# A change to a kernel

A Trainium2 kernel in raw Bass. Each change is traced through the code before it is run; then its result is given, and at the end why.

## The inputs

From the reference program:

~~~python
D_MODEL = 1024
BATCH = 1
SEQ = 256
DEPTH = 2
DEC_BATCH = 1
DEC_SEQ = 64
PAST_LEN = 512
CHUNK = 64
Q_BLOCK = 128
RET_HEADS = 4
RET_DK = D_MODEL // 16
RET_DV = 2 * RET_DK
DIFF_HEADS = 4
DIFF_DH = D_MODEL // 16
DIFF_DV = 2 * DIFF_DH
D_FF = ((8 * D_MODEL // 3 + 255) // 256) * 256
ROPE_THETA = 10000.0
EPS = 1e-6
N_SUB = 3
RET_QK_W = RET_HEADS * RET_DK
RET_V_W = RET_HEADS * RET_DV
DIFF_QK_W = DIFF_HEADS * 2 * DIFF_DH
DIFF_V_W = DIFF_HEADS * DIFF_DV
IN_SIZES = (RET_QK_W, RET_QK_W, RET_V_W, RET_V_W, DIFF_QK_W, DIFF_QK_W, DIFF_V_W)
D_IN = sum(IN_SIZES)
MIX_W = RET_V_W + DIFF_V_W
kernel_name = "hybrid_retention_diffattn_streaming_step"
_drawn_inputs = setup_inputs
def setup_inputs(seed: int = 0) -> dict:
    key = jax.random.key(seed)
    ks = jax.random.split(key, 20)
    f32 = jnp.float32
    nrm = lambda k, shp, s: jax.random.normal(k, shp, f32) * s
    return {
        "x_prompt": nrm(ks[0], (BATCH, SEQ, D_MODEL), 1.0),
        "x_sample": nrm(ks[1], (DEC_BATCH, DEC_SEQ, D_MODEL), 1.0),
        "cache_k": nrm(ks[2], (DEPTH, DEC_BATCH, PAST_LEN, DIFF_HEADS, 2, DIFF_DH), 1.0),
        "cache_v": nrm(ks[3], (DEPTH, DEC_BATCH, PAST_LEN, DIFF_HEADS, DIFF_DV), 1.0),
        "state_ret": nrm(ks[4], (DEPTH, DEC_BATCH, RET_HEADS, RET_DK, RET_DV), 0.5),
        "c_prompt": nrm(ks[5], (BATCH, D_MODEL), 1.0),
        "c_sample": nrm(ks[6], (DEC_BATCH, D_MODEL), 1.0),
        "w_ada": nrm(ks[7], (DEPTH, D_MODEL, N_SUB * 3 * D_MODEL), 0.5 * D_MODEL ** -0.5),
        "b_ada": nrm(ks[8], (DEPTH, N_SUB * 3 * D_MODEL), 0.01),
        "g_norm": 1.0 + nrm(ks[9], (DEPTH, N_SUB, D_MODEL), 0.01),
        "w_ff_up": nrm(ks[10], (DEPTH, 2, D_MODEL, 2 * D_FF), D_MODEL ** -0.5),
        "w_ff_down": nrm(ks[11], (DEPTH, 2, D_FF, D_MODEL), D_FF ** -0.5),
        "w_in": nrm(ks[12], (DEPTH, D_MODEL, D_IN), D_MODEL ** -0.5),
        "w_out": nrm(ks[13], (DEPTH, MIX_W, D_MODEL), MIX_W ** -0.5),
        "g_qk": 1.0 + nrm(ks[14], (DEPTH, 2, DIFF_DH), 0.01),
        "w_lambda": nrm(ks[15], (DEPTH, 4, DIFF_DH), 0.1),
        "g_sub": 1.0 + nrm(ks[16], (DEPTH, DIFF_DV), 0.01),
    }
def setup_inputs(seed=0):
    import zlib
    import numpy as np
    out = dict(_drawn_inputs(seed))
    spreads = {}
    factors = {'g_norm': 4.153, 'g_qk': 5.415, 'w_lambda': 8.0, 'g_sub': 23.549, 'cache_k': 8.0}
    for name, (base, spread) in spreads.items():
        noise = np.random.default_rng([zlib.crc32(name.encode()), seed]).standard_normal(out[name].shape)
        drawn = base * np.exp(spread * noise) if base else spread * noise
        out[name] = __import__('jax').numpy.asarray(drawn.astype(out[name].dtype))
    for name, factor in factors.items():
        out[name] = (out[name] * factor).astype(out[name].dtype)
    return out
~~~

## The kernel

This version passes the check below. Parts that the changes do not touch are left out, as marked.

~~~python
from contextlib import ExitStack
import concourse.bass as bass
from concourse import mybir
import numpy as np
F32 = mybir.dt.float32
F32R = mybir.dt.float32r
ALU = mybir.AluOpType
ACT = mybir.ActivationFunctionType
AX = mybir.AxisListType
P = 128
EPS = 1e-6
CHUNK = 64
PAST = 512
DEPTH = 2
D = 1024
SEQ = 256
DEC = 64
TOK = SEQ + DEC
TOKS = TOK + 2
KB = D // P
D_FF = 2816
FB = D_FF // P
HEADS = 4
DH = 64
DV = 128
ROWS = [P, P, DEC]
COLS = [512, 512, 256]
TILE0 = [0, P, SEQ]
GROUPS = [(0, SEQ), (SEQ, TOK)]
UP, DOWN, IN, OUT = FB, KB, 12, 4
S_UP1, S_DOWN1, S_IN, S_OUT = 0, UP, UP + DOWN, UP + DOWN + IN
S_UP2 = S_OUT + OUT
S_DOWN2 = S_UP2 + UP
STEPS = S_DOWN2 + DOWN
W_STD = 8 * P
W_DOWN = FB // 2 * P
W_POOL_UP, W_POOL_DOWN = 4 * P, W_DOWN - P
POOL_STEPS = UP + DOWN - 2
KINDS = 9
RING = 6
BATCH = 2
ADA_GROUPS = [(0, 0), (0, 1)] + [(0, k) for k in range(2, 9)] + [(1, k) for k in range(9)]
FIRST_GROUPS = 2
FFN_GROUPS = {(0, 0): range(2, 8), (0, 1): range(8, 12), (1, 0): range(12, 17), (1, 1): range(17, 18)}
LAST_PAIRS = 3
def ada_steps(l, f):
# ... lines 47 to 53 stand in the diff
    return [b for b, step in ada_steps(l, f).items() if step == i]
def selects_at(l, f, i):
    return [b // 4 for b, step in ada_steps(l, f).items() if b % 4 == 3 and step + 2 == i]
def copies_at(l, f, i):
    return [b // 4 for b, step in ada_steps(l, f).items() if b % 4 == 3 and step == i]
RQK, RV, RG, DQ, DK, DVAL = range(6)
IN_ORDER = [DK, DQ, DVAL, RQK, RV, RG]
TURN_AT = [10, 12, 14, 16, 17, 18, 19, 22, 24, 26, 38, 39, 42]
K_TILES, Q_TILES = (0, 1, 2), (1, 2, 0)
TURNS = len(TURN_AT)
MIX_ORDER = [(1, 1), (2, 1), (0, 1), (0, 0), (1, 0), (2, 0)]
MIX_BANK = [5, 6, 7, 0, 1, 2]
OUT_BANK = [4, 6, 0, 2]
T_ID, T_SEL = 0, 128
T_DC, T_DS, T_RC, T_RS = 136, 328, 520, 904
T_RET, T_QDEC, T_KDEC, T_CDEC = 1288, 2312, 2440, 2452
T_ALL = 2456
NEG = -1e30
def shape_tables():
    t = np.zeros((P, T_ALL), np.float32)
    t[:, T_ID:T_ID + P] = np.eye(P)
    for j in range(4):
        for g in range(2):
            t[32 * j + g, T_SEL + 4 * g + j] = 1.0
    ret_freq = (1.0 / (np.float32(10000.0) ** np.linspace(0.0, 1.0, 32, dtype=np.float32))).astype(np.float32)
    rope_freq = (1.0 / (np.float32(10000.0) ** (np.arange(0, 64, 2, dtype=np.float32) / 64))).astype(np.float32)
    g = np.log1p(-np.exp2(-5.0 - np.arange(HEADS)))
    for tile in range(3):
        pos = (np.arange(P) % DEC + PAST if tile == 2 else np.arange(P) + tile * P).astype(np.float32)
        a = (pos[:, None] * rope_freq[None, :]).astype(np.float64)
        t[:, T_DC + 64 * tile:T_DC + 64 * tile + 64] = np.concatenate([np.cos(a), np.cos(a)], 1)
        t[:, T_DS + 64 * tile:T_DS + 64 * tile + 64] = np.concatenate([-np.sin(a), np.sin(a)], 1)
        a = (pos[:, None] * ret_freq[None, :]).astype(np.float64)
        c = np.repeat(np.cos(a), 2, 1)
        s = np.stack([-np.sin(a), np.sin(a)], -1).reshape(P, 64)
        for part, f in enumerate((1.0, DH ** -0.5)):
            o = 128 * tile + 64 * part
            t[:, T_RC + o:T_RC + o + 64] = c * f
            t[:, T_RS + o:T_RS + o + 64] = s * f
        if tile == 2:
            for o in (T_RC + 256, T_RS + 256):
                t[DEC:, o:o + 64] = t[DEC:, o + 64:o + 128]
    j, i = np.arange(P)[:, None], np.arange(256)[None, :]
    for h in range(HEADS):
        t[:, T_RET + 256 * h:T_RET + 256 * h + 256] = np.where(i >= j, np.exp(g[h] * np.maximum(i - j, 0)), 0.0)
        a, rows = h // 2, slice(64 * (h % 2), 64 * (h % 2) + 64)
        t[rows, T_QDEC + 64 * a:T_QDEC + 64 * a + 64] = np.exp(g[h] * (np.arange(64) + 1.0))[None, :]
        t[rows, T_CDEC + a] = np.exp(CHUNK * g[h])
        for tile in range(3):
            last = SEQ - 1 - tile * P if tile < 2 else DEC - 1
            t[:, T_KDEC + 4 * tile + h] = np.exp(g[h] * (last - np.arange(P))) if tile < 2 else \
                np.exp(g[h] * (last - np.arange(P) % DEC))
    return t
def layer_tables():
    t = np.zeros((DEPTH, 4), np.float32)
    for l in range(DEPTH):
        init = 0.8 - 0.6 * np.exp(-0.3 * l)
        t[l, :2] = init, (1.0 - init) * np.sqrt(DV)
    return t
def encoder(nc, x_prompt, x_sample, cache_k, cache_v, state_ret, c_prompt, c_sample, w_ada, b_ada, g_norm,
            w_ff_up, w_ff_down, w_in, w_out, g_qk, w_lambda, g_sub, tables, layer_consts,
            y_prompt, y_sample, k_prompt, v_prompt, s_prompt, k_sample, v_sample, s_sample):
    up_d = w_ff_up.rearrange("l f (k p) n -> l f p k n", p=P)
    down_d = w_ff_down.rearrange("l f (k p) n -> l f p k n", p=P)
    ada_d = w_ada.rearrange("l (k p) n -> l p k n", p=P)
    in_d = w_in.rearrange("l (k p) n -> l p k n", p=P)
    out_d = w_out.rearrange("l (k p) n -> l p k n", p=P)
    ck_d = cache_k[:, 0].rearrange("l (t p) h c d -> l p t (h c d)", p=P)
    cv_d = cache_v[:, 0].rearrange("l (t p) h d -> l p t (h d)", p=P)
# ... lines 123 to 129 left out
    with ExitStack() as ctx:
# ... lines 131 to 218 left out
        step_done = sem("step_done")
# ... lines 220 to 222 left out
        ada_used = sem("ada_used")
# ... lines 224 to 281 left out
        def wait_apart(eng, which, value):
            eng.wait_ge(which, value)
            eng.sem_inc(passed, 1)
# ... lines 285 to 295 left out
        def half_cols(s):
            s %= STEPS
            return W_DOWN if S_DOWN1 <= s < S_IN or s >= S_DOWN2 else W_STD
        def pool_count(l, f, p):
            return POOL_STEPS + (l * 2 + f) * POOL_STEPS + p - 1
        def pool_cols(s):
            s %= STEPS
            if S_DOWN1 <= s < S_IN or s >= S_DOWN2:
                return W_POOL_DOWN
            return W_POOL_UP if S_UP1 + 2 <= s < S_DOWN1 or s >= S_UP2 + 2 else 0
# ... lines 306 to 320 left out
            t, half = MIX_ORDER[m]
            blocks = buf[:, 4 * half:4 * half + 4, :]
            return halves(blocks) if (t, half) == (2, 0) else blocks[:, :, TILE0[t]:TILE0[t] + ROWS[t]]
        DIFF_TILES, DIFF_BANK = (1, 2, 0), (6, 6, 7)
        UNITS = ((1, (0, 1)), (1, (2, 3)), (2, (0, 1)), (2, (2, 3)), (0, (0, 1, 2, 3)))
        NU = len(UNITS)
        SCORE_BANK, TURN_BANK, OWN_BANK = 3, 5, 7
        RET_BANK = (0, 1, 2)
        def turn_bank(n):
            return 6 + n % 2 if n < 10 else TURN_BANK
        def head_sums(n, rows):
            o = 48 + 4 * (n % 4)
            return small[0:rows, o:o + HEADS]
        def unit_keys(n):
            qt = UNITS[n][0]
            return (qt + 1) * P if qt < 2 else PAST
        def prob_tile(n):
            qt, heads = UNITS[n]
            w = 512 if qt < 2 else PAST + DEC
            o = probs_at + (n % 2) * 2 * (PAST + DEC)
            return arena[:, o:o + 2 * w].rearrange("p (c k) -> p c k", c=2)
        def head_probs(n, j):
            w = unit_keys(n)
            return prob_tile(n)[:, :, j * w:(j + 1) * w] if UNITS[n][0] < 2 else prob_tile(n)
        def unit_cols(n, what):
            nv = 2 * len(UNITS[n][1]) if UNITS[n][0] < 2 else 2
            o = {"max": 0, "bias": 8, "sum": 16, "own_max": 24, "own_sum": 26, "rec": 28, "ratio": 32}[what]
            nv = {"rec": nv // 2, "ratio": nv // 2}.get(what, nv)
            return unit_s[:, n % 2, o:o + nv]
        @block.sync
        def _(sp):
            for dst, src in ((tab[:, 0:T_DC], tables[:, 0:T_DC]), (c_rows[0:8, :], c_prompt.rearrange("b (k p) -> (b k) p", p=P)),
                             (c_rows[8:16, :], c_sample.rearrange("b (k p) -> (b k) p", p=P))):
                sp.dma_start(dst, src).then_inc(const_landed, 16)
            for l in range(DEPTH):
                sp.dma_start(param_rows[0:72, l, :], b_ada[l].rearrange("(r p) -> r p", p=P)).then_inc(bias_landed, 16)
                sp.dma_start(param_rows[72:96, l, :], g_norm[l].rearrange("s (k p) -> (s k) p", p=P)).then_inc(bias_landed, 16)
            for t in range(3):
                src = x_prompt[0, t * P:(t + 1) * P, :] if t < 2 else x_sample[0]
                sp.dma_start(x_nat[0:ROWS[t], t, :], src).then_inc(x_landed, 16)
            def load(l, s, j, parts):
                if 2 <= s < S_IN + 2 or s >= S_UP2 + 2:
                    f, p = (0, s - S_UP1) if s < S_IN + 2 else (1, s - S_UP2)
                    wait_apart(sp, pool_lo_ready, pool_count(l, f, p - 2) + 2 * j)
                nn = l * (STEPS // 2) + s // 2 + j
                wait_apart(sp, lo_ready, 4 * nn + 2 * (s % 2) + 2)
                if S_IN + 2 <= s < S_OUT + 2:
                    wait_apart(sp, sample_done, l * IN + s - 2 - S_IN + 1)
                for dst, src in parts:
                    sp.dma_start(raw[s % 2][:, dst[0]:dst[1]].rearrange("p (k c) -> p k c", k=dst[2]), src)\
                        .then_inc(raw_landed[s % 2], 16)
            def up_parts(l, f, i):
                return [((hf * W_STD, (hf + 1) * W_STD, KB), up_d[l, f, :, :, bass.ds(hf * D_FF + i * P, P)])
                        for hf in range(2)]
            def load_up(l, f, s, i, j):
                load(l, s, j, up_parts(l, f, i))
            def load_down(l, f, s, m, j):
                load(l, s, j, [((hf * W_DOWN, (hf + 1) * W_DOWN, FB // 2),
                                down_d[l, f, :, hf * (FB // 2):(hf + 1) * (FB // 2), bass.ds(m * P, P)])
                               for hf in range(2)])
            def load_unit(n):
                if n >= 8 * FIRST_GROUPS:
                    before = n - RING if n - RING >= 8 * FIRST_GROUPS else n % RING
                    sp.wait_ge(ada_used, before + 1)
                layer, kind = ADA_GROUPS[n // 8]
                sp.dma_start(ada_slot(n)[:], ada_d[layer, :, n % 8, kind * D:(kind + 1) * D]).then_inc(ada_land(n)[0], 16)
            def load_ffn(l, f, s0):
                for i in range(2, UP + DOWN):
                    if i < UP:
                        load_up(l, f, s0 + i, i, 0)
# ... lines 391 to 396 stand in the diff
                for v in range(2):
                    if f == 0:
                        load_in(l, v)
                    elif l < DEPTH - 1:
                        load(l, STEPS + v, 0, up_parts(DEPTH - 1, 0, v))
            def load_in(l, i):
                cb, kh = IN_ORDER[i // 2], i % 2
                load(l, S_IN + i, 0, [((hf * W_STD, (hf + 1) * W_STD, 2),
                                       in_d[l, :, 4 * kh + 2 * hf:4 * kh + 2 * hf + 2, cb * 512:cb * 512 + 512])
                                      for hf in range(2)])
            for n in range(8 * FIRST_GROUPS):
                load_unit(n)
                if n in (7, 11):
                    load(0, S_UP1 + n // 11, 0, up_parts(0, 0, n // 11))
            for l in range(DEPTH):
                wait_apart(sp, param_used, l + 1)
                for dst, src in (
                        (lam_rows[:], w_lambda[l].rearrange("a b -> (a b)").partition_broadcast(P)),
                        (gqk_rows[:], g_qk[l].rearrange("a b -> (a b)").partition_broadcast(P)),
                        (gsub_rows[:], g_sub[l].partition_broadcast(P)),
                        (layer_c[:], layer_consts[l].partition_broadcast(P))):
                    sp.dma_start(dst, src).then_inc(param_landed, 16)
                if l < 1:
                    sp.dma_start(tab[:, T_DC:], tables[:, T_DC:]).then_inc(tab_landed, 16)
                load_ffn(l, 0, S_UP1)
                for i in (2, 3):
                    load_in(l, i)
                wait_apart(sp, mod_turned, FFN_GROUPS[l, 0][-1] + 1)
                sp.wait_ge(step_done, l * STEPS + S_IN + 2)
                sp.dma_start(scratch, ck_d[l]).then_inc(cache_landed, 16)
                for i in range(4, IN):
                    load_in(l, i)
                    if i == 5:
                        for t in range(4):
                            sp.dma_start(cache_val[t][:], cv_d[l][:, t, :]).then_inc(values_landed, 16)
                        sp.dma_start(state_in[:], st_d[l]).then_inc(state_landed, 16)
                for i in range(OUT):
                    load(l, S_OUT + i, 0, [((hf * W_STD, (hf + 1) * W_STD, 4),
                                            out_d[l, :, 4 * hf:4 * hf + 4, i * 256:i * 256 + 256])
                                           for hf in range(2)])
                for i in range(2):
                    load_up(l, 1, S_UP2 + i, i, 0)
                load_ffn(l, 1, S_UP2)
        @block.tensor
        def _(pe):
            pe.sem_inc(step_done, 2)
            pe.wait_ge(const_landed, 48)
            pe.transpose(ps[:, 7, 0:16], c_rows[:], ident[0:16, 0:16]).then_inc(c_turned, 1)
            pe.wait_ge(x_landed, 48)
            for t in range(3):
                for kb in range(KB):
                    mm = pe.transpose(ps[:, 2 * t + kb // 4, (kb % 4) * P:(kb % 4) * P + ROWS[t]],
                                      x_nat[0:ROWS[t], t, kb * P:(kb + 1) * P], ident[0:ROWS[t], 0:ROWS[t]])
                mm.then_inc(x_turned, 1)
            def sum_squares(n, tail):
                pe.wait_ge(sq_used, n + KB - tail)
                mm = pe.matmul(ps[:, 6, 0:TOK], ones[:], std[:], start=True, stop=(tail == 0))
                for kb in range(KB - tail, KB):
                    pe.wait_ge(sq_ready, n + kb + 1)
                    mm = pe.matmul(ps[:, 6, 0:TOK], ones[:], t_buf[:, kb % 2, :], start=False, stop=(kb == KB - 1))\
                        .then_inc(sq_used, 1)
                if not tail:
                    mm.then_inc(sum_done, 1)
            def stay_busy():
                for _ in range(15):
                    pe.matmul(ps[:, 7, P:2 * P], ones[:], ident, start=True, stop=True)
            def three(out, hi, lo, mhi, mlo, start, stop):
                pe.matmul(out, hi, mhi, start=start, stop=False)
                pe.matmul(out, hi, mlo, start=False, stop=False)
                return pe.matmul(out, lo, mhi, start=False, stop=stop)
            def half_ready(l, s, j, hf):
                nn = l * (STEPS // 2) + s // 2 + j
                pe.wait_ge(lo_ready, 4 * nn + 2 * (s % 2) + 5 + hf)
                if hf == 1 and pool_cols(s):
                    f = 0 if s < S_IN else 1
                    wait_apart(pe, pool_lo_ready, pool_count(l, f, s - (S_UP1, S_UP2)[f]) + 2 * j)
            def banks(l, s, j):
                nn = l * (STEPS // 2) + s // 2 + j
# ... lines 475 to 500 left out
            def up_step(l, s, j, between=None):
# ... lines 502 to 513 left out
                mm.then_inc(step_done, 1)
            def first_up_step(l, s, n, sq0):
# ... lines 516 to 532 left out
                mm.then_inc(step_done, 1)
            def down_step(l, s, j, f, first, between=None):
# ... lines 535 to 546 left out
                mm.then_inc(step_done, 1)
            def ffn(l, f, s0):
# ... lines 549 to 554 left out
                if f == 0:
                    late = pairs_at(l, f, UP + DOWN)
                    for b in late[:2]:
                        ada_pair(b)
                    sum_squares((l * 3 + 1) * KB, 2)
                    ada_pair(late[2])
# ... lines 561 to 583 left out
            def in_sample(l, i):
                s, cb, kh = S_IN + i, i // 2, i % 2
                nn = l * (STEPS // 2) + s // 2
# ... lines 587 to 599 left out
            def in_step(l, i, between):
                s, cb, kh = S_IN + i, i // 2, i % 2
# ... lines 602 to 604 left out
                elif kh == 0 and cb < 3:
                    wait_apart(pe, banks_free, l * STEPS + s + (cb == 1))
# ... lines 607 to 631 left out
                mm.then_inc(step_done, 1)
                if cb == 0:
                    in_sample(l, i)
            def scores(l, n):
# ... lines 636 to 638 left out
                else:
                    wait_apart(pe, banks_free, l * STEPS + S_IN + 6)
# ... lines 641 to 643 left out
                for j, h in enumerate(heads):
# ... lines 645 to 654 left out
            def own_scores(l, n):
# ... lines 656 to 659 left out
                for c in range(2):
                    cs = slice(c * DH, (c + 1) * DH)
                    for j, h in enumerate(UNITS[n][1]):
# ... lines 663 to 680 left out
            def weigh(l, n):
# ... lines 682 to 690 left out
                if qt < 2:
                    for j, h in enumerate(heads):
# ... lines 693 to 696 left out
                else:
                    u = n - 2
                    for i in range(5):
                        keys = slice(0, P) if i < 4 else slice(u * DEC, (u + 1) * DEC)
                        for j, h in enumerate(heads):
# ... lines 702 to 776 left out
            def out_half(l, i, hf):
# ... lines 778 to 786 left out
                if hf == 0:
                    mm.then_inc(step_done, 1)
# ... lines 789 to 824 left out
            for l in range(DEPTH):
# ... lines 826 to 848 left out
                ffn(l, 1, S_UP2)
# ... lines 850 to 857 left out
        def _(act):
# ... lines 859 to 869 left out
            def split(l, s, j=0):
                nn = l * (STEPS // 2) + s // 2 + j
                w = half_cols(s)
                act.wait_ge(raw_landed[s % 2], 32 * nn + 32)
                act.wait_ge(step_done, 2 * nn + s % 2 + 1)
                for hf in range(2):
                    act.activation(w_hi[s % 2][:, hf * w:(hf + 1) * w], raw[s % 2][:, hf * w:(hf + 1) * w],
                                   ACT.Copy).then_inc(hi_ready, 1)
# ... lines 878 to 896 left out
            split(0, 0)
            split(0, 1)
            copy_rows(1)
            def norm_heads(l):
                std_of(l * 3 + 1)
                copy_rows(FFN_GROUPS[l, 0][-1])
                for kb in range(KB):
                    act.wait_ge(hf_ready, l * KB + kb + 1)
                    for g, (a, b) in enumerate(GROUPS):
# ... lines 906 to 908 left out
            def scale_head(n, kb):
                act.wait_ge(x_ready, n * KB + kb + 1)
                for g, (a, b) in enumerate(GROUPS):
# ... lines 912 to 920 left out
            def silu_up(l, s, j, f, i):
                n = l * 2 * FB + f * FB + i
                act.wait_ge(a_ready, n + 1)
                for g, (a, b) in enumerate(GROUPS):
# ... lines 925 to 937 left out
            def ffn(l, f, s0):
                for i in range(UP):
                    silu_up(l, s0 + i, 0, f, i)
                    split(l, s0 + i + 2)
# ... lines 942 to 948 left out
                for m in range(DOWN):
                    if m == DOWN - 1:
                        tail_blocks(l, f, m)
                    if f == 0 or m < 6 or l < DEPTH - 1:
                        split(l, s0 + UP + m + 2)
# ... lines 954 to 969 left out
            for l in range(DEPTH):
# ... lines 971 to 978 left out
                def exps(n):
                    qt, heads = UNITS[n]
                    act.wait_ge(max_ready, l * NU + n + 1)
                    bank, keys = SCORE_BANK, unit_keys(n)
                    for c in range(2):
                        for j in range(len(heads) if qt < 2 else 1):
                            v = c * len(heads) + j if qt < 2 else c
                            bias = unit_cols(n, "bias")[:, v:v + 1]
                            last = act.activation(head_probs(n, j)[:, c, 0:keys], ps[:, bank + c, j * keys:(j + 1) * keys],
                                                  ACT.Exp, bias=bias, scale=DH ** -0.5,
                                                  accum_out=unit_cols(n, "sum")[:, v:v + 1])
                        if qt == 2:
                            last = act.activation(prob_tile(n)[:, c, PAST:PAST + DEC],
                                                  ps[:, OWN_BANK, c * DEC:(c + 1) * DEC], ACT.Exp,
                                                  bias=bias, scale=DH ** -0.5, accum_out=unit_cols(n, "own_sum")[:, c:c + 1])
                    last.then_inc(exp_ready, 1)
                def head_square(n, rows, bank, cols):
                    act.wait_ge(var_ready, l * 12 + 6 + n - (1 if n else 0))
                    return act.activation(nat_b[0:rows, n % 2, 0:cols], ps[0:rows, bank, 0:cols], ACT.Square)
                def diff_square(i):
                    act.wait_ge(diff_done, l * 3 + i + 1)
                    head_square(i, P, DIFF_BANK[i], 512 if i != 1 else 256).then_inc(diff_sq, 1)
                def ret_square(t):
                    act.wait_ge(ret_done, l * 3 + t + 1)
                    head_square(3 + t, P, RET_BANK[t], COLS[t]).then_inc(ret_sq, 1)
                def copy_probs(n):
                    act.wait_ge(p_turned, l * NU + n + 1)
                    last = act.activation(probs_t[:, n % 2, 0:512], ps[:, TURN_BANK, :], ACT.Copy)
                    if UNITS[n][0] == 2:
                        rows = slice((n - 2) * DEC, (n - 1) * DEC)
                        last = act.activation(probs_t[rows, n % 2, 512:640], ps[0:DEC, OWN_BANK, 384:512], ACT.Copy)
                    last.then_inc(p_copied, 1)
                def mix_head(m):
                    t, half = MIX_ORDER[m]
                    act.wait_ge(mix_turned, l * 6 + m + 1)
                    act.activation(mix_dst(m, mix_hi_b), mix_blocks(m), ACT.Copy).then_inc(mix_hi, 1)
                def copy_out(i, dst, done, func=ACT.Copy):
                    for t in (2, 0, 1):
                        if t == 2:
                            act.wait_ge(sample_done, l * IN + i + 1)
                        elif t == 0:
                            act.wait_ge(step_done, l * STEPS + S_IN + i + 3)
                        act.activation(dst[:, t, 0:COLS[t]], ps[:, t, 0:COLS[t]], func).then_inc(done, 1)
                for i in range(5):
                    for n, q in enumerate(TURN_AT):
                        if q // 4 == i:
                            copy_turned(l, n)
                    split(l, S_IN + i + 2)
                    if i in (1, 3):
                        act.wait_ge(step_done, l * STEPS + S_IN + i + 3)
                        for j, t in enumerate((K_TILES, Q_TILES)[i // 2]):
                            c = i // 2 * 3 + j
                            if c >= 2:
                                act.wait_ge(var_ready, l * 12 + c - 1)
                            if t == 2:
                                act.wait_ge(sample_done, l * IN + i + 1)
                            act.activation(nat_b[:, c % 2, 0:COLS[t]], ps[:, i // 2 * 3 + t, 0:COLS[t]], ACT.Square)\
                                .then_inc(nat_sq, 1)
                act.activation(table_probe[:], eps_col[:], ACT.Exp)
                copy_turned(l, 7)
                copy_out(5, v_nat, copied)
                copy_turned(l, 8)
                split(l, S_IN + 7)
                exps(0)
                copy_turned(l, 9)
                copy_probs(0)
                split(l, S_IN + 8)
                exps(1)
                copy_out(7, rqk_raw, rqk_copied)
                copy_probs(1)
                split(l, S_IN + 9)
                exps(2)
# ... lines 1051 to 1059 stand in the diff
                diff_square(1)
                copy_turned(l, 12)
                exps(4)
                split(l, S_OUT)
                copy_probs(4)
                diff_square(2)
                act.activation(table_probe[:], eps_col[:], ACT.Silu)
                copy_out(11, gate_nat, copied, ACT.Silu)
                mix_head(0)
                mix_head(1)
                ret_square(0)
                ret_square(1)
                mix_head(2)
                ret_square(2)
                split(l, S_OUT + 1)
                ready_sqrt()
                for m in range(3, 6):
                    mix_head(m)
                for i in range(OUT):
                    if i < OUT - 1:
                        split(l, S_OUT + i + 2)
                    for m in (2 * i, 2 * i + 1):
                        n = (l * 3 + 1) * KB + m
                        scale_head(l * 3 + 2, m)
                        act.wait_ge(sq_used, KB + n - 1)
                        act.activation(t_buf[:, m % 2, :], x[:, m, :], ACT.Square).then_inc(sq_ready, 1)
                split(l, S_OUT + OUT + 1)
                std_of(l * 3 + 2)
                ffn(l, 1, S_UP2)
            for t in range(3):
                act.wait_ge(y_turned, t + 1)
                act.activation(x_nat[0:ROWS[t], t, :], ps[0:ROWS[t], 2 * t:2 * t + 2, :].rearrange("p a b -> p (a b)"),
                               ACT.Copy).then_inc(y_copied, 1)
        @block.vector
        def _(dve):
            dve.sem_inc(lo_ready, 4)
            dve.sem_inc(banks_free, 2)
            dve.sem_inc(param_used, 1)
            dve.sem_inc(gf_ready, 2)
            dve.sem_inc(x_ready, KB)
            dve.memset(eps_col[:], D * EPS)
            dve.memset(ones[:], 1.0).then_inc(ones_ready, 1)
            dve.wait_ge(x_copied, 3)
            dve.memset(ps[:, 4:6, 0:256], 0.0).then_inc(acc_cleared, 1)
            def split(l, s, j=0):
                nn = l * (STEPS // 2) + s // 2 + j
                w = half_cols(s)
                for hf in range(2):
                    dve.wait_ge(hi_ready, 4 * nn + 2 * (s % 2) + hf + 1)
                    cols = slice(hf * w, (hf + 1) * w - hf * pool_cols(s))
                    dve.tensor_tensor(w_lo[s % 2][:, cols], raw[s % 2][:, cols], w_hi[s % 2][:, cols], ALU.subtract)\
                        .then_inc(lo_ready, 1)
            def take(group):
                layer, kind = ADA_GROUPS[group]
                sub, what = divmod(kind, 3)
                m = slice(kind * KB, (kind + 1) * KB)
                dve.wait_ge(mod_turned, group + 1)
                dve.tensor_tensor(mod[:, :, m].rearrange("p g (j c) -> p g c j", c=2),
                                  ps[:, 7, 0:16].rearrange("p (c g j) -> p g c j", c=2, g=2),
                                  bias_t[:, layer, m].rearrange("p (j c) -> p c j", c=2).unsqueeze(1)
                                  .to_broadcast([P, 2, 2, 4]), ALU.add).then_inc(mod_taken, 1)
                dve.drain()
                if what == 1:
                    gain = gain_t[:, layer, sub * KB:(sub + 1) * KB].unsqueeze(1).to_broadcast([P, 2, KB])
                    dve.tensor_tensor(mod[:, :, m], mod[:, :, m], gain, ALU.mult)
                    dve.drain()
                elif what == 2 and sub != 1:
                    dve.tensor_scalar(mod[:, :, m], mod[:, :, m], 0.5, None, ALU.mult)
                    dve.drain()
            def rstd_of(n):
# ... lines 1130 to 1132 left out
            def norm(l):
                rstd_of(l * 3 + 1)
                def scaled(kb):
                    for g, (a, b) in enumerate(GROUPS):
# ... lines 1137 to 1140 left out
                for kb in range(KB):
# ... lines 1142 to 1147 left out
                    if kb == 2:
                        split(l, S_IN + 1)
            def scale_tail(n, kb):
                dve.wait_ge(hh_ready, n * KB + kb + 1)
                for g, (a, b) in enumerate(GROUPS):
# ... lines 1153 to 1161 left out
            def gate_up(l, s, j, f, i):
                u, n = s % 2, l * 2 * FB + f * FB + i
                nn = l * (STEPS // 2) + s // 2
                dve.wait_ge(step_done, 2 * nn + u + 3)
# ... lines 1166 to 1171 left out
                for g, (a, b) in enumerate(GROUPS):
# ... lines 1173 to 1175 left out
            def update(l, s, j, bank, sub, m, mj):
                kb = m + mj if not isinstance(mj, int) else m + mj
                for g, (a, b) in enumerate(GROUPS):
# ... lines 1179 to 1183 left out
            def down_evac(l, f, m, j=0):
                s = (S_DOWN1, S_DOWN2)[f] + m
                nn = l * (STEPS // 2) + s // 2 + j
                dve.wait_ge(step_done, 2 * nn + s % 2 + 3)
                update(l, s, j, 2 * (s % 2), 2 * f, m, 2 * j)
                dve.drain().then_inc(banks_free, 1)
            def ffn(l, f, s0):
                scales = f == 1 and l < DEPTH - 1
                for i in range(UP):
                    gate_up(l, s0 + i, 0, f, i)
                    split(l, s0 + i + 2)
# ... lines 1195 to 1200 left out
                for m in range(DOWN):
# ... lines 1202 to 1204 left out
                    if m < 6 or m == 6 and (f == 0 or l < DEPTH - 1) or m == 7 and f == 1 and l < DEPTH - 1:
                        split(l, s0 + UP + m + 2)
# ... lines 1207 to 1268 left out
            split(0, 0)
            split(0, 1)
            take(1)
            dve.sem_inc(mod_scaled, 1)
            for l in range(DEPTH):
# ... lines 1274 to 1281 left out
                def rope(i):
# ... lines 1283 to 1289 left out
                    for j, t in enumerate(tiles):
# ... lines 1291 to 1300 left out
                        else:
                            dve.drain().then_inc(banks_free, 1)
                            split(l, S_IN + i + 3)
# ... lines 1304 to 1309 left out
                def rope_ret(t):
                    dve.wait_ge(rqk_copied, l * 3 + (t + 1) % 3 + 1)
                    for q in range(COLS[t] // 256):
                        src = rqk_raw[:, t, 256 * q:256 * q + 256].rearrange("p (n w) -> p n w", n=HEADS)
                        d = rqk_nat[:, t, 256 * q:256 * q + 256].rearrange("p (n w) -> p n w", n=HEADS)
                        o = 128 * t + 64 * q
                        c4 = tab[:, T_RC + o:T_RC + o + 64].unsqueeze(1).to_broadcast([P, HEADS, DH])
                        s4 = tab[:, T_RS + o:T_RS + o + 64].unsqueeze(1).to_broadcast([P, HEADS, DH])
                        rotate(d, src, s4, None, True, t)
                        dve.tensor_tensor(src, src, c4, ALU.mult)
                    dve.drain()
                    dve.tensor_tensor(rqk_nat[:, t, 0:COLS[t]], rqk_nat[:, t, 0:COLS[t]], rqk_raw[:, t, 0:COLS[t]],
                                      ALU.add).then_inc(nat_ready, 1)
# ... lines 1323 to 1372 left out
                    dve.tensor_tensor(sums, sums, unit_e[:, i, 0:heads], ALU.add).then_inc(var_ready, 1)
                def diff_scale(i):
                    heads = 4 if i != 1 else 2
                    sums = head_sums(i, P)
                    power_back(l * 12 + 7 + i, sums)
                    for h in range(heads):
                        hv = slice(h * DV, (h + 1) * DV)
                        last = dve.scalar_tensor_tensor(q_nat[:, DIFF_TILES[i], hv], ps[:, DIFF_BANK[i], hv],
                                                        sums[:, h:h + 1], gsub_c[:], ALU.mult, ALU.mult)
                    last.then_inc(diff_out, 1)
                def maxima(n):
                    qt, heads = UNITS[n]
                    dve.wait_ge(scored, l * NU + n + 1)
                    bank, keys = SCORE_BANK, unit_keys(n)
                    mx = unit_cols(n, "max")
                    if qt < 2:
                        hidden = ps[0:CHUNK, bank:bank + 2, :].rearrange("p c (h k) -> p c h k", k=keys)[:, :, :, keys - CHUNK:]
                        dve.tensor_scalar(hidden, hidden, NEG, None, ALU.add)
                        dve.drain()
                        dve.tensor_reduce(mx.rearrange("p (c h) -> p c h", c=2),
                                          ps[:, bank:bank + 2, :].rearrange("p c (h k) -> p c h k", k=keys), AX.X, ALU.max)
                    else:
                        own = unit_cols(n, "own_max")
                        dve.tensor_reduce(mx, ps[:, bank:bank + 2, :], AX.X, ALU.max)
                        dve.tensor_reduce(own, ps[:, OWN_BANK, 0:2 * DEC].rearrange("p (c k) -> p c k", c=2), AX.X, ALU.max)
                        dve.drain()
                        dve.tensor_tensor(mx, mx, own, ALU.max)
                    dve.drain()
                    dve.tensor_scalar(unit_cols(n, "bias"), mx, -DH ** -0.5, None, ALU.mult).then_inc(max_ready, 1)
                def combine(n):
                    qt, heads = UNITS[n]
                    dve.wait_ge(exp_ready, l * NU + n + 1)
                    sums, rec, ratio = unit_cols(n, "sum"), unit_cols(n, "rec"), unit_cols(n, "ratio")
                    if qt == 2:
                        dve.tensor_tensor(sums, sums, unit_cols(n, "own_sum"), ALU.add)
                        dve.drain()
                    nv = sums.shape[1] // 2
                    dve.reciprocal(rec, sums[:, nv:2 * nv])
                    e = DIFF_TILES.index(qt)
                    first = heads[0] if qt < 2 else n - 2
                    dve.scalar_tensor_tensor(unit_e[:, e, first:first + nv], sums[:, 0:nv], DV * EPS, sums[:, 0:nv],
                                             ALU.mult, ALU.mult)
                    dve.drain()
                    dve.scalar_tensor_tensor(ratio, sums[:, 0:nv], lam_s[:, 5:6], rec, ALU.mult, ALU.mult)
                    dve.drain()
                    for j in range(nv):
                        pr = head_probs(n, j)
                        last = dve.scalar_tensor_tensor(pr[:, 0, :], pr[:, 1, :], ratio[:, j:j + 1], pr[:, 0, :],
                                                        ALU.mult, ALU.add)
                    last.then_inc(p_ready, 1)
                def mix_tail(m):
                    t, half = MIX_ORDER[m]
                    dve.wait_ge(mix_hi, l * 6 + m + 1)
                    dve.tensor_tensor(mix_dst(m, mix_lo_b), mix_blocks(m), mix_dst(m, mix_hi_b), ALU.subtract)\
                        .then_inc(mix_lo, 1)
                split(l, S_IN + 2)
                take(FFN_GROUPS[l, 0][-1])
                dve.drain().then_inc(banks_free, 1)
                split(l, S_IN + 3)
                rope(1)
                dve.drain().then_inc(banks_free, 1)
                split(l, S_IN + 5)
                rope(3)
                dve.sem_inc(banks_free, IN - 4)
                maxima(0)
                split(l, S_IN + 7)
                combine(0)
                maxima(1)
                split(l, S_IN + 8)
                combine(1)
# ... lines 1443 to 1453 stand in the diff
                split(l, S_IN + 11)
                maxima(4)
                diff_sums(1)
                decay_keys()
                diff_scale(1)
                dve.drain()
                combine(4)
                split(l, S_OUT)
                decay(0)
                diff_sums(2)
                decay(1)
                diff_scale(2)
                dve.drain()
                mix_tail(0)
                mix_tail(1)
                ret_sums(0)
                ret_sums(1)
                mix_tail(2)
                dve.wait_ge(copied, l * 9 + 9)
                ret_scale(0)
                ret_sums(2)
                ret_scale(1)
                split(l, S_OUT + 1)
                ret_scale(2)
                dve.wait_ge(state_done, l + 1)
                dve.tensor_copy(state_out[:, 0, :], ps[:, 3, 0:256])
                for a in range(2):
                    last = dve.scalar_tensor_tensor(state_out[:, 1, a * DV:(a + 1) * DV], state_in[:, a, :],
                                                    tab[:, T_CDEC + a:T_CDEC + a + 1], ps[:, 3, 256 + a * DV:256 + (a + 1) * DV],
                                                    ALU.mult, ALU.add)
                last.then_inc(state_copied, 1)
                for m in range(3, 6):
                    mix_tail(m)
                for i in range(OUT):
                    s = S_OUT + i
                    dve.wait_ge(step_done, l * STEPS + s + 3)
                    for m in range(2):
                        update(l, s, 0, OUT_BANK[i] + m, 1, 2 * i + m, 0)
                    dve.drain().then_inc(banks_free, 1)
                    if i == 0:
                        shift_columns(l * 3 + 2)
                    if i < OUT - 1:
                        split(l, s + 2)
                    scale_tail(l * 3 + 2, 2 * i)
                    scale_tail(l * 3 + 2, 2 * i + 1)
                split(l, S_OUT + OUT + 1)
                rstd_of(l * 3 + 2)
                ffn(l, 1, S_UP2)
        @block.gpsimd
        def _(pool):
            pool.sem_inc(g_ready, 2)
            pool.sem_inc(pool_lo_ready, POOL_STEPS)
            pool.memset(minus_half[:], -0.5).then_inc(minus_half_ready, 1)
            pool.wait_ge(minus_half_ready, 1)
            def split(l, s, j=0):
                nn = l * (STEPS // 2) + s // 2 + j
                w = half_cols(s)
                pool.wait_ge(hi_ready, 4 * nn + 2 * (s % 2) + 2)
                cols = slice(2 * w - pool_cols(s), 2 * w)
                pool.tensor_tensor(w_lo[s % 2][:, cols], raw[s % 2][:, cols], w_hi[s % 2][:, cols], ALU.subtract)\
                    .then_inc(pool_lo_ready, 1)
            def g_tail(l, f, i, j=0):
                pool.wait_ge(gh_ready, l * 2 * FB + f * FB + i + 2 * j + 1)
                pool.tensor_tensor(block_of(g_lo, i + 2 * j), f_buf[:, i % 2, :], block_of(g_hi, i + 2 * j), ALU.subtract)\
                    .then_inc(g_ready, 1)
            def add_squares(n, kb):
                pool.wait_ge(sq_ready, n + kb + 1)
                pool.tensor_tensor(std[:], t_buf[:, kb % 2, :], t_buf[:, 0, :] if kb == 1 else std[:], ALU.add)\
                    .then_inc(sq_used, 2 if kb == 1 else 1)
# ... lines 1523 to 1525 left out
            def ffn(l, f, s0):
                for j in range(UP // 2 - 1):
                    for u in range(2):
                        split(l, s0 + u + 2, j)
                        g_tail(l, f, u, j)
                for i in (UP - 2, UP - 1):
                    split(l, s0 + i + 2)
                    g_tail(l, f, i)
                for m in range(DOWN - 2):
                    split(l, s0 + UP + m + 2)
# ... lines 1536 to 1546 left out
            for l in range(DEPTH):
# ... lines 1548 to 1570 left out
                ffn(l, 1, S_UP2)
# ... lines 1572 to 1581 left out
def kernel(**inputs):
# ... lines 1583 to 1591 left out
    for i, shape in enumerate(_OUTS):
# ... lines 1593 to 1596 left out
~~~

## The check

Each version is built for the chip and then run in the instruction-level simulator with its race detector on. The run must end, and the outputs must be finite and agree with the reference within bounds. A version can fail by a data race, a semaphore race, a deadlock, NaN or inf, wrong values, a read of memory that it has not written, or a refusal by the build. The simulator fills memory that was never written with NaN and refuses most reads of bytes that still belong to an earlier tile.

## Change 1, to the kernel above

~~~diff
--- before.py
+++ after.py
@@ -47,7 +47,8 @@
     groups = FFN_GROUPS[l, f]
     pairs = list(range(groups[0] * 4, groups[-1] * 4 + 4))
     late = LAST_PAIRS if f == 0 else 0
-    steps = {b: 2 + i * (24 if late else 26) // max(len(pairs) - late, 20) for i, b in enumerate(pairs[:len(pairs) - late])}
+    steps = {b: 2 + i // 2 * 2 * (24 if late else 26) // max(len(pairs) - late, 20)
+             for i, b in enumerate(pairs[:len(pairs) - late])}
     steps.update({b: UP + DOWN for b in pairs[len(pairs) - late:]})
     return steps
 def pairs_at(l, f, i):
@@ -391,6 +392,8 @@
                     else:
                         load_down(l, f, s0 + i, i - UP, 0)
                     late = pairs_at(l, f, UP + DOWN)
+                    if f == 1 and i == 2:
+                        wait_apart(sp, step_done, l * STEPS + S_UP2 + 2)
                     for b in pairs_at(l, f, i) + ([late[i - UP - DOWN + 3]] if late and i >= UP + DOWN - 3 else []):
                         load_unit(2 * b)
                         load_unit(2 * b + 1)
@@ -1051,9 +1054,9 @@
                 diff_square(0)
                 copy_probs(2)
                 split(l, S_IN + 10)
-                exps(3)
                 copy_turned(l, 10)
                 copy_turned(l, 11)
+                exps(3)
                 copy_out(9, rv_nat, copied)
                 copy_probs(3)
                 split(l, S_IN + 11)
@@ -1443,11 +1446,11 @@
                 maxima(2)
                 split(l, S_IN + 9)
                 combine(2)
+                rope_ret(0)
                 diff_sums(0)
-                rope_ret(0)
+                rope_ret(1)
+                split(l, S_IN + 10)
                 diff_scale(0)
-                split(l, S_IN + 10)
-                rope_ret(1)
                 maxima(3)
                 rope_ret(2)
                 combine(3)
~~~

### Trace

1. The diff, hunk by hunk.
 - `ada_steps`: paired rounding of `steps`. Touches `pairs_at`, `selects_at`, `copies_at`, the ring of 6 ada slots and `ada_used`.
 - `load_ffn` on SP: at f=1, i=2, a `wait_apart` on `step_done`.
 - ACT: `exps(3)` goes behind `copy_turned(10)` and `copy_turned(11)`. Touches banks 3, 4, 7, the turn bank 5, `max_ready`, `exp_ready`.
 - DVE: order becomes rope_ret(0), diff_sums(0), rope_ret(1), split 10, diff_scale(0), maxima(3). Touches `rqk_nat`, bank 6, `nat_ready`, `lo_ready`, `diff_out`.

2. Step values for (0,0): 24 pairs, 3 late, 21 kept, divisor 21. Even i give 2, 4, 6, 8, 11, 13, 15, 18, 20, 22, and i=20 gives 24; odd i copies its even neighbour. For (0,1): 2, 4, 7, 9, 12, 15, 17, 20. For (1,0), 17 kept: 2, 4, 6, 9, 11, 14, 16, 18, 21. For (1,1): 2, 4. All stay inside steps 2 to 29, and every pair appears once, in order.

3. Can the ring deadlock with four units in one step? Unit n waits for `before + 1` with before = n-6, so pair b waits for pair b-3 and pair b+1 for pair b-2. With b even in its list, both belong to earlier steps. At (0,0), units 16 to 19 wait for `n % RING` + 1 = 5, 6, 1, 2, met by the first groups. Late pair 29 (i=27) waits for pair 26, step 22; pair 31 waits for pair 28, step 24. SP stands at most on a step whose weights it has already issued. Closed by `before = n - RING`.

4. Do copies and selects still fit? (0,1): copies at 4, 9, 15, 20; selects at 6, 11, 17, 22; next groups start at 7, 12, 17. The closest case is a select and a group start together at 17. The old table had this at 7 (i=3 at 5, select 7, i=4 at 7). A next group used to begin one step after a copy, and now begins at least two after. Whether PE and the omitted consumers take every element of the list is in omitted lines; `pairs_at` returns a list and SP iterates it.

5. The SP wait. `step_done` starts at 2, so step s complete gives l*STEPS + s + 3. The value l*STEPS + S_UP2 + 2 is out step S_UP2-1. Its weights were issued by the OUT loop, and DVE's `split(l, S_OUT + OUT + 1)` and PE's step need nothing later from SP. No cycle. The second pair formerly went at i=3, whose `load_up` waits for the split of S_UP2+1, which DVE issues after the last out step. The new wait restores that order for the pair moved to i=2. Only PE increments `step_done`.

6. Does ACT now wait in a circle? `copy_turned(10)` and `(11)` need PE turns at q=38 and 39, in step 9. If those need rope_ret outputs, DVE gives 0 and 1 before maxima(3), and even rope_ret(2) comes before combine(3), the first DVE item needing `exp_ready` 4. rope_ret waits for `rqk_copied` 2, 3, 1, from `copy_out(7)`, already past. A cycle would need PE scores(4) ahead of turn 11; those lines are left out. The printed ACT order has `copy_turned(12)` before `exps(4)`, which does not settle it.

7. DVE split 10 now precedes diff_scale(0). Split 10 waits for ACT's split 10, hence `step_done` for step 8. Does PE need `diff_out` inside step 8? Bank 6 serves both `DIFF_BANK[0]` and `[1]`, so weigh(2) must follow diff_scale(0). weigh(2) also needs `copy_probs(2)`, which ACT issues just before split 10. If it sits in step 9, no cycle exists; its placement is in omitted lines. rope_ret(1) needs no PE event of its own in the printed lines.

8. Overwrites. rope_ret(0) moves ahead of diff_sums(0), but follows combine(2), whose `exp_ready` 3 follows ACT's `copy_turned(9)`. So turns 0 to 9 have been read. rope_ret drains before its final add; diff_scale reads `head_sums(0)` at offset 48, used by no printed line of rope_ret. The helpers `rotate` and `diff_sums` are partly omitted.

9. exps(3) later: it writes probability slot 1, last read by PE's turn of unit 1, waited for in `copy_probs(1)`. Its banks 3, 4, 7 are released by `exp_ready`, incremented after the last read. combine(3) still waits for it. Counts of `nat_ready`, `var_ready`, `lo_ready` and `max_ready` keep their order.

10. Weighing: no certain fault appears. The riskiest access is the second pair's load into ada slots at f=1, i=2, closed by `wait_apart(sp, step_done, l * STEPS + S_UP2 + 2)`. What remains is a possible deadlock through the unprinted PE order (steps 6 and 7), less likely than a pass. Forecast: it passes.

Verdict before the run: it passes the check (chance of passing: 74 in 100).

### Result

The version passed the check. It also gave the right result on a Trainium2 chip.

## Why change 1 passed

A near version failed with a data race:

~~~text
RaceCondition: Single-core race (core 0)
WRITE(ada_raw0_51) without proper synchronization with prior op READ(mix_lo_b_76) which is PE instruction #2651, but this WRITE is only synchronized with PE instructions through #2628. The current op is SDMA packets on HWDGE queue of SP (qSPDynamicHW) engines 0,1,2,3,4,5,6,7,8,9,10,11,12,13,14,15 (#185 on engine 0).
Prior Instruction I-4495 :  PE Matmult out=[dt.float32@ps_set+1536:[[4096, 128], [1, 320]]] in=[dt.float32r@mix_lo_b_76_set+2240:[[2560, 128], [1, 320]], dt.float32r@w_hi1_set+1920:[[2816, 128], [1, 128]]] start_tensor_calc=False stop_tensor_calc=False tile_size=(128, 128) tile_position=(0, 0) 
[cut]
~~~

From that version to this one:

~~~diff
--- before.py
+++ after.py
@@ -393,4 +393,6 @@
                         load_down(l, f, s0 + i, i - UP, 0)
                     late = pairs_at(l, f, UP + DOWN)
+                    if f == 1 and i == 2:
+                        wait_apart(sp, step_done, l * STEPS + S_UP2 + 2)
                     for b in pairs_at(l, f, i) + ([late[i - UP - DOWN + 3]] if late and i >= UP + DOWN - 3 else []):
                         load_unit(2 * b)
~~~

It could most easily have broken in the ada ring. The message shows `ada_raw0_51` sharing bytes with `mix_lo_b_76`, which PE matmuls read in the out projection.

With the new `ada_steps`, both first pairs of f = 1 load at i = 2. For l = 0 they are units 64 to 67, and units modulo RING = 6 give slots 4, 5, 0, 1 (likely, since `ada_slot` is not printed). For l = 1 units 136 to 139 give the same.

Formerly the second pair went at i = 3. Its `load_up` needed `lo_ready` from `split(l, S_OUT + OUT + 1)`, which DVE issues after waiting for the last out step. At i = 2 `load_up` needs `lo_ready` only up to the split of S_UP2 = 46, issued before that.

The PE matmul named in the message writes at element 1536, bank 3 (`OUT_BANK[3] + 1`), with `w_hi1`: odd out step 45. The sole addition between the versions, `wait_apart(sp, step_done, l * STEPS + S_UP2 + 2)` under its `if`, waits for l*STEPS + 48, which is step 45 done (2 + 46).

The rule, from the message: a DMA write must be ordered after the engine reads of the same bytes. The near version on a chip: not run.

The trace in hindsight. The forecast was right. Step 5 decided it: it found that the pair moved from i = 3 to i = 2 loses the order after the last out step, and that the new wait restores it. It did not name the `mix_lo_b` bytes, which the message supplies. Recounted: the step tables, the ring waits 5, 6, 1, 2, and the value for step S_UP2-1 all hold. Steps 4, 6, 7 and 8 left doubts on left-out PE lines and helpers; the pass settles the deadlock doubts of 6 and 7 for this version, and reports no fault from the doubts of 4 and 8.

To carry over. When a change moves a DMA load to an earlier step of a ring whose slots overlay other buffers, find which wait at the old step ordered it after the overlay's last reader. Then check that the new place has a wait of at least that reach.
